# A change to a kernel

A Trainium2 kernel in Tile for eight cores. Each change is traced through the code before it is run; then its result is given, and at the end why.

## The inputs

From the reference program:

~~~python
D_MODEL = 1024
BATCH = 1
SEQ = 256
DEPTH = 1
GRID_W = 64
CTX_LEN = 256
RET_HEADS = 8
RET_QK_DIM = 128
RET_V_DIM = 256
RET_QK = RET_HEADS * RET_QK_DIM
RET_V = RET_HEADS * RET_V_DIM
RET_CHUNK = 128
ROPE_BASE = 10000.0
CONV_DIM = D_MODEL
CONV_WIDTH = 31
N_BRANCHES = 2
N_GROUPS = 4
EXPERTS_PER_GROUP = 8
N_EXPERTS = N_GROUPS * EXPERTS_PER_GROUP
EXPERT_TOP_K = 2
EXPERT_FF = 512
LN_EPS = 1e-5
ALPHA = (2.0 * DEPTH) ** 0.25
BETA = (8.0 * DEPTH) ** -0.25
Q_OFF = 0
K_OFF = Q_OFF + RET_QK
V_OFF = K_OFF + RET_QK
G_OFF = V_OFF + RET_V
GLU_OFF = G_OFF + RET_V
GATE_OFF = GLU_OFF + 2 * CONV_DIM
IN_COLS = GATE_OFF + N_BRANCHES * D_MODEL
kernel_name = 'hybrid_retention_conformer_hmoe_block'
~~~

The reference program's inputs, by name, type and shape, before any split over the cores:

~~~text
x: bfloat16 [1, 256, 1024]
c: bfloat16 [1, 1024]
ctx: bfloat16 [1, 256, 1024]
c_ctx: bfloat16 [1024]
w_ada: bfloat16 [1, 1024, 6144]
b_ada: bfloat16 [1, 6144]
w_in: bfloat16 [1, 1024, 10240]
b_in: bfloat16 [1, 10240]
ret_decay_fwd: bfloat16 [1, 8]
ret_decay_bwd: bfloat16 [1, 8]
w_ret_out: bfloat16 [1, 2048, 1024]
conv_dw: bfloat16 [1, 31, 1024]
conv_dw_b: bfloat16 [1, 1024]
conv_ln_g: bfloat16 [1, 1024]
conv_ln_b: bfloat16 [1, 1024]
w_conv_out: bfloat16 [1, 1024, 1024]
b_conv_out: bfloat16 [1, 1024]
w_mix_out: bfloat16 [1, 1024, 1024]
b_mix_out: bfloat16 [1, 1024]
ln1_g: bfloat16 [1, 1024]
ln1_b: bfloat16 [1, 1024]
w_router_grp: bfloat16 [1, 1024, 4]
b_router_grp: bfloat16 [1, 4]
w_router_exp: bfloat16 [1, 1024, 32]
b_router_exp: bfloat16 [1, 32]
w_exp_gate: bfloat16 [1, 32, 1024, 512]
w_exp_up: bfloat16 [1, 32, 1024, 512]
w_exp_down: bfloat16 [1, 32, 512, 1024]
ln2_g: bfloat16 [1, 1024]
ln2_b: bfloat16 [1, 1024]
~~~

## The kernel

This version passes the check below. Parts that the changes do not touch are left out, as marked.

~~~python
import math
import numpy as np
import ml_dtypes
import concourse.bass as bass
from concourse import mybir
BF = mybir.dt.bfloat16
F32 = mybir.dt.float32
I32 = mybir.dt.int32
AF = mybir.ActivationFunctionType
OP = mybir.AluOpType
AX = mybir.AxisListType
GROUPS = [list(range(8))]
ALPHA = 2.0 ** 0.25
EPS = 1e-5
CAP = 64
XC = 32
GATE = (1, 3, 3, 2)
CHUNKS = ((0, 512), (512, 256), (768, 256))
CORES = ("core_a", "core_b", "hbm")
def input_shard_spec():
    return {
        "w_exp_gate": (None, CORES, None, None),
# ... lines 23 to 35 left out
def _rope_tables():
    t = np.arange(256)
    r = (t // 64).astype(np.float32)
    col = (t % 64).astype(np.float32)
    inv = (10000.0 ** (-np.arange(32, dtype=np.float32) / 32)).astype(np.float32)
    ang = np.concatenate([r[:, None] * inv, col[:, None] * inv], axis=-1)
    ang = np.concatenate([ang, ang], axis=-1)
    cs = np.stack([np.cos(ang).T, np.sin(ang).T], axis=1)
    return np.ascontiguousarray(cs.astype(ml_dtypes.bfloat16))
def kernel(tc, ins, outs):
    nc = tc.nc
    V, S, T, G, SP = nc.vector, nc.scalar, nc.tensor, nc.gpsimd, nc.sync
# ... lines 48 to 50 left out
    with (
        tc.tile_pool(name="sb", bufs=1) as sb,
        tc.tile_pool(name="ps", bufs=1, space=bass.MemoryType.PSUM) as psp,
    ):
# ... lines 55 to 60 left out
        def st(shape, dt, name):
            return sb.tile(shape, dt, name=name, tag=shared.get(name, name))
        turn = [0, 7]
        def ps(shape=None, dt=F32, name="acc"):
            tag = f"acc{turn[0] % turn[1]}"
            turn[0] += 1
            return psp.tile(shape or [128, 512], dt, name=name, tag=tag, bufs=1)
        bulk = []
        gate = [None]
        def big(out_, in_, depth=3):
            d = SP.dma_start(out=out_, in_=in_)
            if len(bulk) >= depth:
                tc.add_manual_dep(d.ins, bulk[-depth].ins.name, sync_dep, reason="limit queued bytes")
            if gate[0] is not None:
                tc.add_manual_dep(d.ins, gate[0].ins.name, sync_dep, reason="queue behind an exchange")
                gate[0] = None
            bulk.append(d)
            return d
# ... lines 79 to 95 left out
        ):
            def xchg(k, dst, pieces, **kw):
                inc = 0
                for d, s in pieces:
                    inc += cc.remote_dma_broadcast_einops(d, s, remote_sem=cc.sems[k], **kw)
                cc.wait_inc(cc.sems[k], inc, acquire=[dst])
# ... lines 102 to 173 left out
            V.memset(lg[:, 6:7], lnscale)
            id_b = st([128, 128], BF, "id_b")
            V.tensor_scalar(id_b[:], iof[:, 0:128], pf[:], None, op0=OP.is_equal)
            id_f = st([128, 128], F32, "id_f")
            V.tensor_scalar(id_f[:], iof[:, 0:128], pf[:], None, op0=OP.is_equal)
# ... lines 179 to 198 left out
            def heat(n):
                p_w = ps()
                for _ in range(n):
                    T.matmul(p_w[:], warm[:, 0:128], warm[:], start=True, stop=True)
# ... lines 203 to 205 left out
            def tr_in(src, p_ts, tt):
                for k in range(8):
                    r_ = T.transpose(p_ts[k // 4][:, k % 4, 128 * tt:128 * tt + 128], src[:, tt, 128 * k:128 * k + 128], id_b[:])
                return r_
            p_xt = [ps([128, 4, 256], BF, "tr") for _ in range(2)]
            tr_in(x_sb, p_xt, 0)
            heat(2)
# ... lines 213 to 222 left out
            tr_in(x_sb, p_xt, 1)
            p_br = ps([128, 64], BF, "tr")
            T.transpose(p_br[:, 0:16], bar[:], id_b[0:16, 0:16])
            T.transpose(p_br[:, 16:26], bcr[:], id_b[0:10, 0:10])
            V.tensor_copy(x_t[:, 0:4, :], p_xt[0][:])
            S.copy(x_t[:, 4:8, :], p_xt[1][:])
            brt = st([128, 26], F32, "brt")
            V.tensor_copy(brt[:], p_br[:, 0:26])
# ... lines 231 to 269 left out
            def small(n):
                for o_, i_ in smalls[:n]:
                    SP.dma_start(out=o_, in_=i_)
                del smalls[:n]
# ... lines 274 to 281 left out
            def load(count):
                for key in todo[:count]:
                    if len(key) == 3:
# ... lines 285 to 287 left out
                        dd[e, kk] = sb.tile([128, 4, 512], BF, name=t_, tag=homes.get(key, t_))
                        big(dd[e, kk][:], ins[nm][0, e].rearrange("(k p) c -> p k c", p=128)[:, 4 * kk:4 * kk + 4, :])
                    else:
# ... lines 291 to 293 left out
                        w_ed[key] = sb.tile([128, 4, wd], BF, name=t_, tag=early[e] if n == 0 else shared[t_])
# ... lines 295 to 305 left out
            def bias4(t_, lo):
                return t_[:, lo:lo + 8].rearrange("p (r m) -> p m r", m=2).unsqueeze(3).to_broadcast([128, 2, 4, 2])
# ... lines 308 to 311 left out
            def modul(dst, src, k, c, act):
                r = 2 * (k // 2) + c
                sc, sh = mt[:, k % 2, 8 + r:9 + r], mt[:, k % 2, r:r + 1]
                if act:
                    S.activation(dst[:, k, :], src[:, k, :], AF.Identity, scale=sc, bias=sh)
                else:
                    V.tensor_scalar(dst[:, k, :], src[:, k, :], sc, sh, op0=OP.mult, op1=OP.add)
# ... lines 319 to 330 left out
            def proj_t(dst, w, act):
                for k in range(8):
                    T.matmul(dst, w[:, k, :], act[:, k, :], start=(k == 0), stop=(k == 7))
            def proj(dst, w, b, act, tt):
                for k in range(8):
                    T.matmul(dst, act[:, k, 128 * tt:128 * tt + 128], w[:, k, :], start=(k == 0), stop=False)
                T.matmul(dst, top[:], brow[:, b, :], start=False, stop=True)
            p_zb = ps()
            proj_t(p_zb[:, 0:256], w_zb, u_t)
            p_cr = ps([128, 64], BF, "tr")
            T.transpose(p_cr[:, 0:32], crow[:], id_b[0:32, 0:32])
            p_d = ps()
            T.matmul(p_d[:, 0:2], ones_b[0:1, 0:128], dec[0:1, :], start=True, stop=True)
# ... lines 344 to 352 left out
            for cb in range(4):
                for a in range(4):
                    T.matmul(p_ws[32 * a:32 * a + 32, 8 * cb:8 * cb + 8], id_b[:, 32 * cb:32 * cb + 32],
                             w_tap[:].rearrange("p (t a) -> p t a", a=4)[:, :, a], start=True, stop=True, tile_position=(0, 32 * a))
            V.tensor_scalar(zsig[:], zsig[:], 0.5, 0.5, op0=OP.mult, op1=OP.add)
# ... lines 358 to 373 left out
            for cb in range(4):
                p_zs = ps()
                for a in range(4):
                    T.matmul(p_zs[32 * a:32 * a + 32, 0:284], id_b[:, 32 * cb:32 * cb + 32], zp[:, a:a + 284], start=True, stop=True,
                             tile_position=(0, 32 * a))
                if cb % 2 == 0:
                    V.tensor_copy(z_st[cb][:], p_zs[:, 0:284])
                else:
                    S.copy(z_st[cb][:], p_zs[:, 0:284])
            p_k = ps()
            proj_t(p_k[:, 0:256], w_k, u_t)
# ... lines 385 to 400 left out
            for t in range(8):
                for cb in range(4):
                    T.matmul(p_cv[32 * cb:32 * cb + 32, 0:256], dgs[:, 8 * cb + t, :], z_st[cb][:, 4 * t:4 * t + 256],
                             start=(t == 0), stop=(t == 7), tile_position=(0, 32 * cb))
            p_ct = [ps([128, 4, 256], BF, "tr") for _ in range(2)]
            for tt in range(2):
                tr_in(c_sb, p_ct, tt)
            p_rot = ps()
            T.matmul(p_rot[:], rot_m[:], qk[:].rearrange("p a t -> p (a t)"), start=True, stop=True)
            p_cb = ps([128, 64], BF, "tr")
            T.transpose(p_cb[:, 0:4], crw[:], id_b[0:4, 0:4])
            ccol = st([128, 4], F32, "ccol")
            V.tensor_copy(ccol[:], p_cb[:, 0:4])
# ... lines 414 to 417 left out
            V.tensor_copy(c_t[:, 0:4, :], p_ct[0][:])
            S.copy(c_t[:, 4:8, :], p_ct[1][:])
            p_v = ps()
            proj(p_v[:, 0:256], w_v, 0, u_t, 0)
            p_st = ps()
            for n, z_ in enumerate((zc, zq)):
                for tt in range(2):
                    T.matmul(p_st[:, 2 * n + tt:2 * n + tt + 1], z_[:, 128 * tt:128 * tt + 128], ones_b[:, 0:1], start=True, stop=True)
            p_zt = ps([128, 2, 128], BF, "tr")
            for tt in range(2):
                T.transpose(p_zt[:, tt, :], zc[:, 128 * tt:128 * tt + 128], id_b[:])
            m_s = st([128, 4], F32, "m_st")
            V.tensor_copy(m_s[:], p_st[:, 0:4])
# ... lines 431 to 480 left out
            for tt in range(2):
                V.tensor_scalar(zn[:, tt, :], p_zt[:, tt, :], rs4[:, tt:tt + 1], zr[:, tt:tt + 1], op0=OP.subtract, op1=OP.mult)
            p_zu = ps([128, 2, 128], BF, "tr")
            for tt in range(2):
                T.transpose(p_zu[:, tt, :], zn[:, tt, :], id_b[:])
            V.tensor_tensor(s_c[:], p_s2[:].rearrange("p (a t) -> p a t", a=2), cmat[:], op=OP.mult)
            zs = st([128, 256], BF, "zs")
# ... lines 488 to 521 left out
            def y_out(dst, it, hf, lhs, w_, scale):
                p_y = ps()
                for n, l_ in enumerate(lhs):
                    T.matmul(p_y[:], l_, w_[n], start=(n == 0), stop=(n == len(lhs) - 1))
                o_ap, p_yv = dst[:, 4 * hf:4 * hf + 4, it, :], p_y[:].rearrange("p (s c) -> p s c", s=4)
                if hf == 0:
                    return V.tensor_copy(o_ap, p_yv) if scale is None else V.tensor_scalar(o_ap, p_yv, scale, None, op0=OP.mult)
                return S.copy(o_ap, p_yv) if scale is None else S.activation(o_ap, p_yv, AF.Copy, scale=scale)
            for it in range(2):
                for hf in range(2):
# ... lines 532 to 541 left out
            T.matmul(p_b[0:32, :], top[:, 0:32], bada[:], start=False, stop=True, tile_position=(0, 0))
            p_rt = ps([128, 2, 2, 128], BF, "tr")
            for it in range(2):
                for vt in range(2):
                    T.transpose(p_rt[:, vt, it, :], ret[:, it, 128 * vt:128 * vt + 128], id_b[:])
            S.copy(ret_t[:], p_rt[:].rearrange("p v i t -> p v (i t)"))
            gab = st([128, 2, 256], F32, "gab")
            p_gt = ps()
# ... lines 550 to 569 left out
            def col_sum(r_t, h):
                p_ys[h] = ps()
                for rr in range(8):
                    T.matmul(p_ys[h][:, 0:128], r_t[:, rr, 128 * h:128 * h + 128], id_b[:], start=(rr == 0), stop=(rr == 7))
            vb = st([128, 5, 256], F32, "vb")
            for n in range(5):
                p_q = ps()
                T.matmul(p_q[:, 0:256], sel_b[:], vrow[:, n, :], start=True, stop=True)
                S.copy(vb[:, n, :], p_q[:, 0:256])
            p_x = ps()
            for j in range(4):
                T.matmul(p_x[32 * j:32 * j + 32, 0:256], id_b[0:32, 0:32], x32[:, 256 * j:256 * j + 256], start=True, stop=True,
                         tile_position=(0, 32 * j))
            xb = st([128, 256], F32, "xb")
# ... lines 584 to 599 left out
            for h in range(2):
                for hf in range(2):
                    p_e = ps()
                    T.matmul(p_e[:], mgt[:, 128 * h:128 * h + 128], w_mx[:, 512 * hf:512 * hf + 512], start=True, stop=True)
                    if hf == 0:
                        V.tensor_copy(mxs[:, h, 512 * hf:512 * hf + 512], p_e[:])
                    else:
                        gate[0] = S.copy(mxs[:, h, 512 * hf:512 * hf + 512], p_e[:])
                xchg((2, 13)[h], r_mx[h][:], [(r_mx[h][:], mxs[:, h, :])], rearrange="R (S p) f -> S (R p) f")
            load(GATE[2])
            mb = st([128, 4, 256], F32, "mb")
            for q in range(3):
                p_q = ps()
                T.matmul(p_q[:, 0:256], sel_f[:, q, :], r_b[:], start=True, stop=True)
                if q == 2:
                    S.add(mb[:, q, :], p_q[:, 0:256], 1.0)
                else:
                    S.copy(mb[:, q, :], p_q[:, 0:256])
            gtm, shf, scf = (mb[:, q, :] for q in range(3))
            bmx, g1, b1, g2, b2 = (vb[:, n, :] for n in range(5))
            vt_ = st([128, 256], F32, "vt_")
            V.tensor_tensor(vt_[:], gtm, bmx, op=OP.mult)
            V.tensor_tensor(xb[:], xb[:], vt_[:], op=OP.add)
            g2s = st([128, 256], F32, "g2s")
            b2s = st([128, 256], F32, "b2s")
            V.tensor_tensor(g2s[:], g1, scf, op=OP.mult)
            V.tensor_tensor(b2s[:], b1, scf, op=OP.mult)
            V.tensor_tensor(b2s[:], b2s[:], shf, op=OP.add)
            heat(6)
            p_mx = ps()
            for h in range(2):
                for j in range(4):
                    T.matmul(p_mx[32 * j:32 * j + 32, 0:256], f16[:, h, :], r_mx[h][:, 256 * j:256 * j + 256],
                             start=(h == 0), stop=(h == 1), tile_position=(0, 32 * j))
            S.activation(expw[:], eps_r[:], AF.Exp)
            def col_norm(r, stt, eps, gain, bias, name):
                sq = st([128, 256], F32, name + "_sq")
                S.activation(sq[:], r, AF.Square, accum_out=stt[:, 1:2])
                V.tensor_scalar(stt[:, 2:3], stt[:, 0:1], -1.0, None, op0=OP.mult)
                p_n = ps()
                T.matmul(p_n[:, 0:3], ones_f[0:1, :], eps, start=True, stop=False)
                T.matmul(p_n[:, 0:3], gsum[:], stt[:, 0:3], start=False, stop=True)
                mv = st([128, 4], F32, name + "_mv")
                V.tensor_copy(mv[:, 0:3], p_n[:, 0:3])
                mv_i = V.scalar_tensor_tensor(mv[:, 3:4], mv[:, 0:1], mv[:, 2:3], mv[:, 1:2], op0=OP.mult, op1=OP.add)
                G.tensor_tensor(mv[:, 3:4], mv[:, 3:4], nhalf[:, 0:1], op=OP.pow)
                t_ = st([128, 256], F32, name + "_t")
                V.scalar_tensor_tensor(t_[:], r, mv[:, 0:1], gain, op0=OP.subtract, op1=OP.mult)
                return t_, mv, mv_i
            uf = st([128, 256], F32, "uf")
            uh = st([128, 256], BF, "uh")
            n1 = st([128, 256], F32, "ln1_r")
            stt1 = st([128, 3], F32, "ln1_st")
            V.tensor_tensor(n1[:], p_mx[:, 0:256], gtm, op=OP.mult)
            V.scalar_tensor_tensor(n1[:], n1[:], 1.0, xb[:], op0=OP.mult, op1=OP.add, accum_out=stt1[:, 0:1])
            t1, mv1, _ = col_norm(n1[:], stt1, eps_r[0:1, 0:3], g2s[:], b2s[:], "ln1")
            p_gf = [ps() for _ in range(2)]
            for j in range(4):
                T.matmul(p_gf[j // 2][:, 256 * (j % 2):256 * (j % 2) + 256], e3[:, j:j + 1].to_broadcast([128, 128]), r_b[:], start=True, stop=True)
            gtfb = st([128, 1024], BF, "gtfb")
            for hf in range(2):
                S.activation(gtfb[:, 512 * hf:512 * hf + 512], p_gf[hf][:], AF.Copy, scale=1.0 / ALPHA)
            V.scalar_tensor_tensor(uf[:], t1[:], mv1[:, 3:4], b2s[:], op0=OP.mult, op1=OP.add)
            gate[0] = V.scalar_tensor_tensor(uh[:], t1[:], mv1[:, 3:4], b2s[:], op0=OP.mult, op1=OP.add)
            xchg(5, u_all[:], [(u_all[:, :, 256 * j:256 * j + 256], uh[32 * j:32 * j + 32, :]) for j in range(4)], repeat="R (h p) f -> S (R p) h f", sizes={"h": 2})
            load(GATE[3])
            p_t = ps()
            for hf in range(2):
                T.transpose(p_t[:, 128 * hf:128 * hf + 128], uf[:].rearrange("p (c n) -> p n c", n=2)[:, hf], id_f[:])
            ut2 = st([128, 2, 128], F32, "ut2")
            V.tensor_copy(ut2[:, 0, :], p_t[:, 0:128])
            S.copy(ut2[:, 1, :], p_t[:, 128:256])
            p_l = ps()
            T.matmul(p_l[0:32, 0:36], ones_f[0:1, 0:32], b_rf[:], start=True, stop=False)
            for n in range(2):
                for j in range(4):
                    T.matmul(p_l[0:32, 0:36], ut2[:, n, 32 * j:32 * j + 32], w_rf[:, 2 * j + n, :], start=False, stop=(n == 1 and j == 3))
            p_es = [psp.tile([128, 512], F32, name=f"p_es{n}", tag=f"acc{3 + n}", bufs=1) for n in range(4)]
            for n in range(9):
                T.matmul(p_es[n % 4][:], warm[:, 0:128], warm[:], start=True, stop=n < 5)
            turn[:] = [0, 3]
            rc = st([32, 16], F32, "rc")
            V.tensor_reduce(rc[:, 0:1], p_l[0:32, 0:4], axis=AX.X, op=OP.max)
            pen = st([32, 4], F32, "pen")
            V.tensor_scalar(pen[:], p_l[0:32, 0:4], rc[:, 0:1], -1e30, op0=OP.is_lt, op1=OP.mult)
            V.tensor_scalar(rc[:, 8:9], rc[:, 0:1], -1.0, None, op0=OP.mult)
            gsm = st([32, 4], F32, "gsm")
            S.activation(gsm[:], p_l[0:32, 0:4], AF.Exp, bias=rc[:, 8:9], accum_out=rc[:, 3:4])
            elm = st([32, 4, 8], F32, "elm")
            elf = elm[:].rearrange("p g e -> p (g e)")
            V.tensor_tensor(elm[:], p_l[0:32, 4:36].rearrange("p (g e) -> p g e", g=4), pen[:].unsqueeze(2).to_broadcast([32, 4, 8]), op=OP.add)
            m8 = st([32, 8], F32, "m8")
            V.max(m8[:], elf)
            V.tensor_tensor(rc[:, 1:2], m8[:, 0:1], m8[:, 1:2], op=OP.subtract)
            S.activation(rc[:, 2:3], rc[:, 1:2], AF.Tanh, scale=0.5)
            S.activation(expw[:], eps_r[:], AF.Silu)
            V.reciprocal(rc[:, 4:5], rc[:, 3:4])
            V.tensor_scalar(rc[:, 5:6], rc[:, 4:5], 0.5, None, op0=OP.mult)
            cmb = st([32, 4, 32], F32, "cmb")
            for n in range(2):
                V.tensor_scalar(cmb[:, n, :], elf, m8[:, n:n + 1], rc[:, 5:6], op0=OP.is_equal, op1=OP.mult)
            V.tensor_tensor(cmb[:, 2, :], cmb[:, 0, :], cmb[:, 1, :], op=OP.subtract)
            V.tensor_tensor(cmb[:, 3, :], cmb[:, 0, :], cmb[:, 1, :], op=OP.add)
            gate[0] = V.scalar_tensor_tensor(cmb[:, 0, :], cmb[:, 2, :], rc[:, 2:3], cmb[:, 3, :], op0=OP.mult, op1=OP.add)
            xchg(6, w_my[:], [(w_my[:], cmb[:, 0, :])], rearrange="R (h p) (S e) -> S (R p) h e", sizes={"h": 2})
            load(99)
            msk = st([128, 2, 4], BF, "msk")
            V.tensor_scalar(msk[:], w_my[:], 0.0, None, op0=OP.is_gt)
            p_c = ps()
            mskf = msk[:].rearrange("p h e -> p (h e)")
            T.matmul(p_c[:, 0:8], tri[:], mskf, start=True, stop=False)
            T.matmul(p_c[:, 4:8], ones_b[:, 0:128], msk[:, 0, :], start=False, stop=True)
            p_n = ps()
            for h in range(2):
                T.matmul(p_n[0:1, 0:4], ones_b[:, 0:1], msk[:, h, :], start=(h == 0), stop=(h == 1))
            pos = st([128, 8], F32, "pos")
            V.tensor_scalar(pos[:], mskf, -1e6, 1e6, op0=OP.mult, op1=OP.add)
            V.tensor_tensor(pos[:], pos[:], p_c[:, 0:8], op=OP.add)
            cnt = st([1, 1], I32, "cnt")
            V.tensor_reduce(cnt[:], p_n[0:1, 0:4], axis=AX.X, op=OP.max)
            p_h0 = psp.tile([128, 512], F32, name="p_h0", tag="res", bufs=1)
            for n in range(4):
                T.matmul(p_h0[:], warm[:, 0:128], u_all[:, 0, 0:512] if n == 0 else warm[:], start=True, stop=n < 3)
            P1 = st([128, 2, 4, CAP], BF, "P1")
            Pw = st([128, 2, 4, CAP], BF, "Pw")
            def one_hot(dst):
                V.tensor_tensor(dst[:].rearrange("p h e c -> p (h e) c"), iof[:, 0:CAP].unsqueeze(1).to_broadcast([128, 8, CAP]),
                                pos[:].unsqueeze(2).to_broadcast([128, 8, CAP]), op=OP.is_equal)
            one_hot(P1)
            NS = 4 * CAP
            xg = st([128, 8, NS], BF, "xg")
            hsb = [st([128, 2, 4, CAP], BF, f"hsb{ep}") for ep in range(2)]
            pwt = st([128, 2, 256], BF, "pwt")
            ysl = [st([128, 2, wd], BF, f"ysl{n}") for n, (_, wd) in enumerate(CHUNKS)]
            def gather(src):
                for kk in range(4):
                    p_g = ps()
                    for k2 in range(2):
                        k = 2 * kk + k2
                        for h in range(2):
                            T.matmul(p_g[:, 256 * k2:256 * k2 + 256], u_all[:, h, 128 * k:128 * k + 128],
                                     src[:, h].rearrange("p e c -> p (e c)"), start=(h == 0), stop=(h == 1))
                    o_ap = xg[:, 2 * kk:2 * kk + 2, :]
                    i_ap = p_g[:].rearrange("p (k s) -> p k s", k=2)
                    if kk % 2 == 0:
                        V.tensor_copy(o_ap, i_ap)
                    else:
                        S.copy(o_ap, i_ap)
            def weigh(src):
                V.tensor_tensor(Pw[:].rearrange("p h e c -> p (h e) c"), src[:].rearrange("p h e c -> p (h e) c"),
                                w_my[:].rearrange("p h e -> p (h e)").unsqueeze(2).to_broadcast([128, 8, CAP]), op=OP.mult)
            def weigh_t():
                for ep in range(2):
                    p_t = ps([128, 2, 128], BF, "tr")
                    for h in range(2):
                        T.transpose(p_t[:, h, :], Pw[:, h, 2 * ep:2 * ep + 2, :].rearrange("p e c -> p (e c)"), id_b[:])
                    S.copy(pwt[:, ep, :].rearrange("p (h t) -> p h t", h=2), p_t[:])
            def gate_up(e):
                p_h = p_h0 if e == 0 else ps()
                def mm(gu, w, f, k, first, last):
                    T.matmul(p_h[:, 256 * gu + CAP * f:256 * gu + CAP * f + CAP], w[e, k // 4][:, k % 4, 128 * f:128 * f + 128],
                             xg[:, k, CAP * e:CAP * e + CAP], start=first, stop=last)
                if e == 0:
                    for k in range(8):
                        for gu, w in ((0, w_eg), (1, w_eu)):
                            for f in range(4):
                                mm(gu, w, f, k, False, (k, gu, f) == (7, 1, 3))
                else:
                    for gu, w in ((0, w_eg), (1, w_eu)):
                        for f in range(4):
                            for k in range(8):
                                mm(gu, w, f, k, k == 0, k == 7)
                hsi = sb.tile([128, 256], F32, name="hsi", tag="hsi", bufs=2)
                S.activation(hsi[:], p_h[:, 0:256], AF.Silu)
                V.tensor_tensor(hsb[e // 2][:, e % 2].rearrange("p f c -> p (f c)"), hsi[:], p_h[:, 256:512], op=OP.mult)
            def down(n, ep):
                lo, wd = CHUNKS[n]
                p_d = ps()
                for f in range(4):
                    for e2 in range(2):
                        e = 2 * ep + e2
                        T.matmul(p_d[64 * e2:64 * e2 + 64, 0:wd], hsb[ep][:, e2, f, :], w_ed[n, e][:, f, :],
                                 start=(f == 0), stop=(f == 3), tile_position=(0, 64 * e2))
                V.tensor_tensor(ysl[n][:, ep, :], p_d[:, 0:wd], gtfb[:, lo:lo + wd], op=OP.mult)
            def es_ap(n, h):
                return p_es[h][:] if n == 0 else p_es[n + 1][:, 256 * h:256 * h + 256]
            def scatter(n, last):
                lo, wd = CHUNKS[n]
                for ep in range(2):
                    for h in range(2):
                        T.matmul(es_ap(n, h), pwt[:, ep, 128 * h:128 * h + 128], ysl[n][:, ep, :],
                                 start=False, stop=last and ep == 1 and (n == 0 or h == 1))
            top_cnt = nc.values_load(cnt[:])
            msend = st([128, 2, 1024], BF, "msend")
            px = msend[:, 0, 0:256].rearrange("p (h e c) -> p h e c", h=2, e=4)
            htok = msend[:, 0, 512:1024]
            pwx = msend[:, 1, 0:256]
            yx = (msend[:, 0, 512:1024], msend[:, 0, 256:512], msend[:, 1, 256:512])
            hx = msend[:, 1, 512:1024].rearrange("p (f s) -> p f s", f=4)
            pos2 = st([128, 8], F32, "pos2")
            def more_in():
                pxf = px.rearrange("p h e c -> p (h e) c")
                V.tensor_tensor(pxf, iof[:, 0:XC].unsqueeze(1).to_broadcast([128, 8, XC]), pos2[:].unsqueeze(2).to_broadcast([128, 8, XC]), op=OP.is_equal)
                for kk in range(2):
                    p_g = ps()
                    for k in range(4):
                        for h in range(2):
                            T.matmul(p_g[:, 128 * k:128 * k + 128], u_all[:, h, 512 * kk + 128 * k:512 * kk + 128 * k + 128],
                                     px[:, h].rearrange("p e c -> p (e c)"), start=(h == 0), stop=(h == 1))
                    (V.tensor_copy, S.copy)[kk](xg[:, 4 * kk:4 * kk + 4, 0:128], p_g[:].rearrange("p (k s) -> p k s", k=4))
                V.tensor_tensor(pxf, pxf, w_my[:].rearrange("p h e -> p (h e)").unsqueeze(2).to_broadcast([128, 8, XC]), op=OP.mult)
                p_gu = [ps() for _ in range(2)]
                for p_h, w in zip(p_gu, (w_eg, w_eu)):
                    for k in range(8):
                        for e in range(4):
                            T.matmul(p_h[XC * e:XC * e + XC, :], xg[:, k, XC * e:XC * e + XC], w[e, k // 4][:, k % 4, :],
                                     start=(k == 0), stop=(k == 7), tile_position=(0, XC * e))
                p_t = ps([128, 2, 128], BF, "tr")
                for h in range(2):
                    T.transpose(p_t[:, h, :], px[:, h].rearrange("p e c -> p (e c)"), id_b[:])
                S.copy(pwx, p_t[:].rearrange("p h t -> p (h t)"))
                for hf in range(2):
                    hsi = sb.tile([128, 256], F32, name="hsi", tag="hsi", bufs=2)
                    S.activation(hsi[:], p_gu[0][:, 256 * hf:256 * hf + 256], AF.Silu)
                    V.tensor_tensor(htok[:, 256 * hf:256 * hf + 256], hsi[:], p_gu[1][:, 256 * hf:256 * hf + 256], op=OP.mult)
                p_f = ps([128, 4, 128], BF, "tr")
                for f in range(4):
                    T.transpose(p_f[:, f, :], htok[:, 128 * f:128 * f + 128], id_b[:])
                S.copy(hx, p_f[:])
            def more_out():
                def spread(n):
                    for h in range(2):
                        T.matmul(es_ap(n, h), pwx[:, 128 * h:128 * h + 128], yx[n], start=False, stop=False)
                for n in range(3):
                    lo, wd = CHUNKS[n]
                    p_d = ps()
                    for f in range(4):
                        for e in range(4):
                            T.matmul(p_d[XC * e:XC * e + XC, 0:wd], hx[:, f, XC * e:XC * e + XC], w_ed[n, e][:, f, :],
                                     start=(f == 0), stop=(f == 3), tile_position=(0, XC * e))
                    V.tensor_tensor(yx[n], p_d[:, 0:wd], gtfb[:, lo:lo + wd], op=OP.mult)
                    if n:
                        spread(n - 1)
                spread(2)
            with tc.If(top_cnt < CAP + XC + 1, preferred_fallthrough_block=False) as most:
                pass
            with most.Else():
                V.tensor_scalar(pos2[:], pos[:], -float(CAP + XC), None, op0=OP.add)
                with tc.For_i(CAP + XC, top_cnt, XC):
                    more_in()
                    more_out()
                    V.tensor_scalar(pos2[:], pos2[:], -float(XC), None, op0=OP.add)
            gather(P1)
            weigh(P1)
            ah = st([128, 256], F32, "ah")
            V.scalar_tensor_tensor(ah[:], n1[:], mv1[:, 0:1], g1, op0=OP.subtract, op1=OP.mult)
            V.scalar_tensor_tensor(ah[:], ah[:], mv1[:, 3:4], b1, op0=OP.mult, op1=OP.add)
            ahh = st([128, 2, 256], BF, "ahh")
            V.tensor_copy(ahh[:, 0, :], ah[:])
            V.tensor_tensor(ahh[:, 1, :], ah[:], ahh[:, 0, :], op=OP.subtract)
            for e in range(4):
                gate_up(e)
                if e == 3:
                    with tc.If(top_cnt < CAP + 1, preferred_fallthrough_block=False) as fits:
                        pass
                    with fits.Else():
                        V.tensor_scalar(pos2[:], pos[:], -float(CAP), None, op0=OP.add)
                        more_in()
                if e == 0:
                    weigh_t()
                if e == 2:
                    p_mo = psp.tile([128, 512], F32, name="p_mo", tag="res", bufs=1)
                    for n in range(2):
                        T.matmul(p_mo[:, 0:256], id_b[:], ahh[:, n, :], start=(n == 0), stop=False)
            def send(n):
                lo, wd = CHUNKS[n]
                scatter(n, True)
                p_e0, p_e1 = es_ap(n, 0), es_ap(n, 1)
                if n == 2:
                    V.tensor_copy(msend[:, 0, lo:lo + wd], p_e0)
                else:
                    S.copy(msend[:, 0, lo:lo + wd], p_e0)
                S.copy(msend[:, 1, lo:lo + wd], p_e1)
                xchg((7, 10, 12)[n], r_m[n][:], [(r_m[n][:], msend[:, :, lo:lo + wd])], rearrange="R (S p) h f -> S (R p) h f")
            down(0, 0)
            down(0, 1)
            down(1, 0)
            with tc.If(top_cnt < CAP + 1, preferred_fallthrough_block=False) as fits:
                pass
            with fits.Else():
                more_out()
            send(0)
            down(1, 1)
            down(2, 0)
            send(1)
            down(2, 1)
            send(2)
            for n, (lo, wd) in enumerate(CHUNKS):
                for h in range(2):
                    for j in range(lo // 256, (lo + wd) // 256):
                        T.matmul(p_mo[32 * j:32 * j + 32, 0:256], f16[:, h, :], r_m[n][:, h, 256 * j - lo:256 * j - lo + 256],
                                 start=False, stop=(h == 1), tile_position=(0, 32 * j))
            fo = st([128, 256], BF, "fo")
            stt2 = st([128, 3], F32, "ln2_st")
            V.tensor_reduce(stt2[:, 0:1], p_mo[:, 0:256], axis=AX.X, op=OP.add)
            t2, mv2, _ = col_norm(p_mo[:, 0:256], stt2, eps_2[0:1, 0:3], g2, b2, "ln2")
            V.scalar_tensor_tensor(fo[:], t2[:], mv2[:, 3:4], b2, op0=OP.mult, op1=OP.add)
            for n in range(2):
                xchg((8, 11)[n], fin[n][:], [(fin[n][:, :, 256 * j:256 * j + 256], fo[64 * n + 32 * j:64 * n + 32 * j + 32, :]) for j in range(2)],
                     repeat="R (h p) f -> S (R p) h f", sizes={"h": 2})
            for n, q in enumerate((SP, S)):
                q.dma_start(out=out[0].rearrange("(h p) c -> p h c", p=128)[:, :, 512 * n:512 * n + 512], in_=fin[n][:])
~~~

## The check

Each version is built for the chip and then run in the instruction-level simulator with its race detector on. The run must end, and the outputs must be finite and agree with the reference within bounds. A version can fail by a data race, a semaphore race, a deadlock, NaN or inf, wrong values, a read of memory that it has not written, or a refusal by the build. The simulator fills memory that was never written with NaN and refuses most reads of bytes that still belong to an earlier tile. Tile gives a tile its slot at its first write; tiles of one tag take their slots in the order in which the code first writes them, while other ready work may be reordered; a deadlock over slots is found when the kernel is built.

## Change 1, to the kernel above

~~~diff
--- before.py
+++ after.py
@@ -798,6 +798,8 @@
             hx = msend[:, 1, 512:1024].rearrange("p (f s) -> p f s", f=4)
             pos2 = st([128, 8], F32, "pos2")
             def more_in():
+                kept = list(turn)
+                turn[:] = [0, 2]
                 pxf = px.rearrange("p h e c -> p (h e) c")
                 V.tensor_tensor(pxf, iof[:, 0:XC].unsqueeze(1).to_broadcast([128, 8, XC]), pos2[:].unsqueeze(2).to_broadcast([128, 8, XC]), op=OP.is_equal)
                 for kk in range(2):
@@ -808,16 +810,16 @@
                                      px[:, h].rearrange("p e c -> p (e c)"), start=(h == 0), stop=(h == 1))
                     (V.tensor_copy, S.copy)[kk](xg[:, 4 * kk:4 * kk + 4, 0:128], p_g[:].rearrange("p (k s) -> p k s", k=4))
                 V.tensor_tensor(pxf, pxf, w_my[:].rearrange("p h e -> p (h e)").unsqueeze(2).to_broadcast([128, 8, XC]), op=OP.mult)
+                p_t = ps([128, 2, 128], BF, "tr")
+                for h in range(2):
+                    T.transpose(p_t[:, h, :], px[:, h].rearrange("p e c -> p (e c)"), id_b[:])
+                S.copy(pwx, p_t[:].rearrange("p h t -> p (h t)"))
                 p_gu = [ps() for _ in range(2)]
                 for p_h, w in zip(p_gu, (w_eg, w_eu)):
                     for k in range(8):
                         for e in range(4):
                             T.matmul(p_h[XC * e:XC * e + XC, :], xg[:, k, XC * e:XC * e + XC], w[e, k // 4][:, k % 4, :],
                                      start=(k == 0), stop=(k == 7), tile_position=(0, XC * e))
-                p_t = ps([128, 2, 128], BF, "tr")
-                for h in range(2):
-                    T.transpose(p_t[:, h, :], px[:, h].rearrange("p e c -> p (e c)"), id_b[:])
-                S.copy(pwx, p_t[:].rearrange("p h t -> p (h t)"))
                 for hf in range(2):
                     hsi = sb.tile([128, 256], F32, name="hsi", tag="hsi", bufs=2)
                     S.activation(hsi[:], p_gu[0][:, 256 * hf:256 * hf + 256], AF.Silu)
@@ -826,7 +828,10 @@
                 for f in range(4):
                     T.transpose(p_f[:, f, :], htok[:, 128 * f:128 * f + 128], id_b[:])
                 S.copy(hx, p_f[:])
+                turn[:] = kept
             def more_out():
+                kept = list(turn)
+                turn[:] = [0, 2]
                 def spread(n):
                     for h in range(2):
                         T.matmul(es_ap(n, h), pwx[:, 128 * h:128 * h + 128], yx[n], start=False, stop=False)
@@ -841,6 +846,7 @@
                     if n:
                         spread(n - 1)
                 spread(2)
+                turn[:] = kept
             with tc.If(top_cnt < CAP + XC + 1, preferred_fallthrough_block=False) as most:
                 pass
             with most.Else():
@@ -857,9 +863,13 @@
             ahh = st([128, 2, 256], BF, "ahh")
             V.tensor_copy(ahh[:, 0, :], ah[:])
             V.tensor_tensor(ahh[:, 1, :], ah[:], ahh[:, 0, :], op=OP.subtract)
+            turn[0] = 1
             for e in range(4):
+                if e == 3:
+                    turn[0] = 0
                 gate_up(e)
                 if e == 3:
+                    turn[0] = 2
                     with tc.If(top_cnt < CAP + 1, preferred_fallthrough_block=False) as fits:
                         pass
                     with fits.Else():
~~~

### Trace

1. The diff, in order.
 - `more_in` saves `turn`, sets it to `[0, 2]`: its `ps()` tags become acc0/acc1 only.
 - In `more_in` the `p_t` transposes and `S.copy(pwx, ...)` move ahead of `p_gu`: PSUM tag order, `px`, `pwx` in `msend`.
 - `turn[:] = kept` ends `more_in`; the same save and restore goes round `more_out`.
 - `turn[0] = 1` before the expert loop, `turn[0] = 0` before `gate_up(3)`, `turn[0] = 2` after it. Only tag choice changes; no semaphore, shape or index does.

2. Value of `turn` on entry. After `turn[:] = [0, 3]`, `p_c` takes acc0 and `p_n` acc1; `p_h0` uses "res". So `turn` is `[2, 3]` at the `most` branch. `kept` is a copy made by `list(turn)`, and slice assignment changes the shared list in place, so no scope error arises. The old loop body drew 6 + 3 tiles, 9 = 0 mod 3, so `gather` started at acc2; now the restore gives 2, again acc2.

3. Tags in `more_in`: `p_g` kk=0 acc0, kk=1 acc1, `p_t` acc0, `p_gu[0]` acc1, `p_gu[1]` acc0, `p_f` acc1. Does a pair of live tiles ever share a tag? `p_t` needs `p_g` 0 drained by `V.tensor_copy`. `p_gu[0]` needs `S.copy` of kk=1. `p_gu[1]` needs `p_t` drained by `S.copy(pwx, ...)`, which now precedes it in code. `p_f` needs `p_gu[0]`, whose last reader is the hf=1 Silu; `htok` halves are both written before the transposes of `p_f`. With the old order and two tags, `p_t` would have taken the first `p_gu` slot before its readers; the move removes that cycle.

4. Are the bytes right after the move? `p_t` transposes `px`; the line scaling `pxf` by `w_my` still stands before it, and that line follows the gather matmuls that read unscaled `px`. `pwx` is `msend[:, 1, 0:256]`; `htok` is `[:, 0, 512:1024]`, `hx` is `[:, 1, 512:1024]`, `px` is `[:, 0, 0:256]`. All are disjoint from `pwx`. In later trips of the loop the former `pwx` reader is `spread(2)` of the trip before, a tracked read in front of the back edge.

5. `more_out` draws acc0, acc1, acc0 for n = 0, 1, 2. The third waits for `V.tensor_tensor(yx[0], ...)`, which depends only on the first tile's matmuls. `spread(0)` stands between them on the PE and needs `yx[0]` and `pwx`, both ready by then. In the loop, first trip: `p_g` 0 follows `p_c` in acc0, already read into `pos`. Middle trip: acc0 was last `p_d` n=2, read into `yx[2]`. Last trip exits with all drained, so `gather` finds free slots.

6. Main path. `gather`: acc2, acc0, acc1, acc2. Then `turn[0] = 1`: `weigh_t` takes acc1 and acc2. `gate_up(1)` takes 3 % 3 = acc0, `gate_up(2)` acc1, and `turn[0] = 0` gives `gate_up(3)` acc0. Is acc0 free twice within three tiles? The former holder is `gate_up(1)`, read by Silu and the V product into `hsb`; neither depends on `gate_up(3)`. `hsi` has two slots, and its third user waits only on the V product of the first. No cycle.

7. Across the branch: `more_in` starts in acc0, which holds expert 3. Its readers are traced before the branch, so the slot frees. `down(0, 0)` takes acc2 (last: `weigh_t` ep=1, drained by `S.copy`), `down(0, 1)` acc0, `down(1, 0)` acc1. `more_out` then waits for the V products into `ysl`, again traced before it. Restored `turn` is 5: `down(1, 1)` acc2, `down(2, 0)` acc0, `down(2, 1)` acc1, `p_n` of `col_norm` 8 % 3 = acc2. None reaches acc3 to acc6, where `p_es` accumulates, nor "res" with `p_mo`.

8. Accumulation bits in reused banks. The Trainium skill's PSUM page says a starting matmul clears bits over its bank and quadrants only. Each `gate_up` group for e ≥ 1 ends its eight k before the next starts; `p_gu` and `p_d` groups interleaved by e lie in separate 32- or 64-partition column tiles. The first matmul in every reused bank has `start`, so stale bits from `p_t` or `p_f` do not enter. Every tile is at most 2 KiB a partition, one bank as before.

9. Weighing: no shape, operand or wait protocol changed, and each tag sequence drains in code order. The riskiest new access is `p_gu[1]` in acc0 after `p_t`; it is closed by `S.copy(pwx, ...)` now standing before it. The forecast is a pass; the remaining doubt is slot handling over the conditional blocks.

Verdict before the run: it passes the check (chance of passing: 92 in 100).

### Result

The version passed the check.

## Why change 1 passed

A near version deadlocked:

~~~text
concourse.bass_interp.DeadlockException: Deadlock detected!
Tile tr_1177 (needed by I-1178, InstMatmult from kernel.py::821) is waiting for a slot of tag 'acc0' of pool 'ps' (bufs=1); all of that tag's slots are held by acc_1111.
If the tiles on a line above must be live at the same time, raise bufs= for their tag or give some of them another tag.
Core 0, ins I-1179, InstMatmult from kernel.py::821 deadlocked waiting for instruction I-1178, InstMatmult from kernel.py::821 to start in instruction I-1179
Core 0, ins I-1180, InstTensorCopy from kernel.py::822 deadlocked waiting for instruction I-1179, InstMatmult from kernel.py::821 to complete in instruction I-1180
[cut]
~~~

From that version to this one:

~~~diff
--- before.py
+++ after.py
@@ -811,4 +811,8 @@
                     (V.tensor_copy, S.copy)[kk](xg[:, 4 * kk:4 * kk + 4, 0:128], p_g[:].rearrange("p (k s) -> p k s", k=4))
                 V.tensor_tensor(pxf, pxf, w_my[:].rearrange("p h e -> p (h e)").unsqueeze(2).to_broadcast([128, 8, XC]), op=OP.mult)
+                p_t = ps([128, 2, 128], BF, "tr")
+                for h in range(2):
+                    T.transpose(p_t[:, h, :], px[:, h].rearrange("p e c -> p (e c)"), id_b[:])
+                S.copy(pwx, p_t[:].rearrange("p h t -> p (h t)"))
                 p_gu = [ps() for _ in range(2)]
                 for p_h, w in zip(p_gu, (w_eg, w_eu)):
@@ -817,8 +821,4 @@
                             T.matmul(p_h[XC * e:XC * e + XC, :], xg[:, k, XC * e:XC * e + XC], w[e, k // 4][:, k % 4, :],
                                      start=(k == 0), stop=(k == 7), tile_position=(0, XC * e))
-                p_t = ps([128, 2, 128], BF, "tr")
-                for h in range(2):
-                    T.transpose(p_t[:, h, :], px[:, h].rearrange("p e c -> p (e c)"), id_b[:])
-                S.copy(pwx, p_t[:].rearrange("p h t -> p (h t)"))
                 for hf in range(2):
                     hsi = sb.tile([128, 256], F32, name="hsi", tag="hsi", bufs=2)
~~~

`more_in` now draws only acc0 and acc1, one buffer each, for six tiles, and it could most easily have broken at `p_t`. In this version the tags run `p_g` acc0, acc1, `p_t` acc0, `p_gu` acc1, acc0, `p_f` acc1. `S.copy(pwx, ...)` empties `p_t` before `p_gu[1]` needs acc0.

The near version writes `p_t` after both `p_gu` tiles, so its order is acc0, acc1, acc0, acc1, acc0, acc1, and `p_t` asks for acc0 while `p_gu[0]` holds it. The message says this: tr_1177 waits for acc0, held by acc_1111. The 64 `p_gu` matmuls fit between acc_1111 and tr_1177, with one number left for the second tile, so acc_1111 is `p_gu[0]`.

Its last readers, the two Silu activations, come later in the code, behind `S.copy(pwx, ...)` on ScalarE, whose written order `tc.manual_schedule()` keeps. That copy waits for the transposes, as I-1180 waits for I-1179. The Silu edge is likely, since the message is cut.

The rule comes from the code and the message: a `bufs=1` tag needs its holder's last reader to be free of the next tile. In the kernel before the change, three tags put `p_t` on the slot of the second `p_g`, already copied out.

The trace in hindsight. The forecast was right, for the right cause. Step 3 decided it: it listed the six tags and named the old order with two tags as a cycle, which the near version's deadlock confirms, although it did not name the ScalarE copy standing ahead of the Silus.

Step 5 has one false phrase, "depends only on the first tile's matmuls". The product into `yx[0]` also reads `gtfb` and overwrites the bytes of `htok` (`msend[:, 0, 512:1024]`), so it follows the `p_f` transposes too. Both come earlier, so the finding stands.

The tag counts of steps 2, 6 and 7 recount correctly; step 2 assumes that the left-out lines of `load` draw no `ps()` tile. The result settles the doubt over slots across the conditional blocks for the checker; a chip run is not run.

To carry over. When a helper is cut to fewer single-buffer PSUM tags, list its tiles in first-write order. For each reuse under `tc.manual_schedule()`, as here, check that the old holder's last reader does not stand behind a consumer of the new tile on the same engine.
